# A change to a kernel

A Trainium2 kernel in raw Bass for eight cores. Each change is traced through the code before it is run; then its result is given, and at the end why.

## The inputs

From the reference program:

~~~python
D_MODEL = 1024
BATCH = 8
SEQ = 8192
DEPTH = 1
N_META = 16
BLOCK = 128
PAD = BLOCK - N_META
HG_HEADS = 4
HG_K = 128
HG_V = 128
HG_KW = HG_HEADS * HG_K
HG_VW = HG_HEADS * HG_V
SUB = 16
ATT_HEADS = 8
ATT_KV_HEADS = 2
HEAD_DIM = 64
ATT_QW = ATT_HEADS * HEAD_DIM
ATT_KVW = ATT_KV_HEADS * HEAD_DIM
WINDOW = 128
ROPE_THETA = 10000.0
N_BRANCH = 2
D_FF = ((-(-8 * D_MODEL // 3) + 255) // 256) * 256
EPS = 1e-5
ALPHA = (2.0 * DEPTH) ** 0.25
BETA = (8.0 * DEPTH) ** -0.25
SPLIT_SIZES = (HG_KW, HG_KW, HG_VW, HG_VW, ATT_QW, ATT_KVW, ATT_KVW, N_BRANCH * D_MODEL)
IN_W = sum(SPLIT_SIZES)
kernel_name = "hgrn2_swa_sink_hybrid_deepnorm"
def setup_inputs(seed: int = 0) -> dict:
    key = jax.random.key(seed)
    ks = jax.random.split(key, 18)
    f32 = jnp.float32
    nrm = lambda k, shape, s: jax.random.normal(k, shape, f32) * s
    return {
        "x": nrm(ks[0], (BATCH, SEQ, D_MODEL), 1.0),
        "meta_tokens": nrm(ks[1], (N_META, D_MODEL), 1.0),
        "ln_emb_g": 1.0 + nrm(ks[2], (D_MODEL,), 0.02),
        "ln_emb_b": nrm(ks[3], (D_MODEL,), 0.02),
        "w_in": nrm(ks[4], (DEPTH, D_MODEL, IN_W), D_MODEL ** -0.5),
        "hg_lower_bounds": nrm(ks[5], (DEPTH + 1, HG_KW), 0.1),
        "hg_norm_g": 1.0 + nrm(ks[6], (DEPTH, HG_V), 0.02),
        "attn_sinks": nrm(ks[7], (DEPTH, ATT_HEADS), 0.5),
        "w_branch_hg": nrm(ks[8], (DEPTH, HG_VW, D_MODEL), HG_VW ** -0.5),
        "w_branch_attn": nrm(ks[9], (DEPTH, ATT_QW, D_MODEL), ATT_QW ** -0.5),
        "w_out": nrm(ks[10], (DEPTH, D_MODEL, D_MODEL), BETA * D_MODEL ** -0.5),
        "ln1_g": 1.0 + nrm(ks[11], (DEPTH, D_MODEL), 0.02),
        "ln1_b": nrm(ks[12], (DEPTH, D_MODEL), 0.02),
        "w_ffn_in": nrm(ks[13], (DEPTH, D_MODEL, 2 * D_FF), D_MODEL ** -0.5),
        "w_ffn_out": nrm(ks[14], (DEPTH, D_FF, D_MODEL), BETA * D_FF ** -0.5),
        "ln2_g": 1.0 + nrm(ks[15], (DEPTH, D_MODEL), 0.02),
        "ln2_b": nrm(ks[16], (DEPTH, D_MODEL), 0.02),
    }
~~~

## The kernel

This version passes the check below. Parts that the changes do not touch are left out, as marked.

~~~python
import math
from contextlib import ExitStack
import numpy as np
import concourse.bass as bass
import concourse.mybir as mybir
from concourse.bass_utils import run_bass_kernel_spmd
F32 = mybir.dt.float32
BF16 = mybir.dt.bfloat16
AF = mybir.ActivationFunctionType
ALU = mybir.AluOpType
AX = mybir.AxisListType
D = 1024
SEQ = 8192
NTILES = SEQ // 128 + 1
N_META = 16
PAD = 112
IN_W = 4864
WA = 2816
D_FF = 2816
NJ = D_FF // 128
EPS = 1e-5
ALPHA = 2.0 ** 0.25
NCORES = 8
DMA_SCRATCH = 4096
BASE = 4224
TOP = 229344
class Buf:
    __slots__ = ("name", "w", "r", "lo", "hi", "phase", "met")
    def __init__(self, name, lo=0, hi=0, phase=0):
        self.name = name
        self.w = None
        self.r = []
        self.lo = lo
        self.hi = hi
        self.phase = phase
        self.met = False
class Bank(Buf):
    __slots__ = ("i", "left")
    def __init__(self):
        Buf.__init__(self, "bank")
        self.i = None
        self.left = 0
class Op:
    __slots__ = ("eng", "fn", "deps", "idx", "milestone", "semval", "dma", "dmacount", "reads", "writes",
                 "cost", "part", "left", "after", "ready", "banks", "kb", "tab", "port")
    def __init__(self, eng, fn, dma, reads, writes):
        self.eng = eng
        self.fn = fn
        self.deps = {}
        self.milestone = False
        self.semval = None
        self.dma = dma
        self.dmacount = None
        self.reads = list(reads)
        self.writes = list(writes)
COST = {"pe": 1.73, "act": 0.6, "dve": 0.69, "pool": 0.8, "sp": 0.33}
HOP = 0.15
LAND = 2.0
RATE = {"sp": 250.0, "pool": 190.0}
RING = 2
SPARE = 2
TABLES = ("et", "el", "st")
SWITCH = 1.28
def arrange(ops, slots):
    bufs = {}
    for n, o in enumerate(ops):
        o.idx = n
        o.deps = {}
# ... lines 69 to 84 left out
        o.deps.pop(id(o), None)
        o.left = len(o.deps)
        o.after = []
        o.ready = 0.0
        o.banks = []
        for b in list(o.reads) + list(o.writes):
            if isinstance(b, Bank) and b not in o.banks:
                o.banks.append(b)
                b.left += 1
# ... lines 94 to 96 left out
    for o in ops:
        if o.banks:
            parts[o.part] = parts.get(o.part, 0) + 1
    free = [0.0] * 8
    held = [False] * 8
# ... lines 102 to 109 left out
    out = []
    while len(out) < len(ops):
        oldest = min(parts) if parts else 0
        pick = None
        for e in Sched.ENGS:
            for o in ready[e]:
                at = max(clock[e], o.ready)
                if o.port:
                    at = max(at, port)
                if o.dma is not None and e == "pool":
                    at = max(at, landed[e][-RING])
                need = sum(1 for b in o.banks if b.i is None)
                if need:
                    idle = sorted(free[i] for i in range(8) if not held[i])
                    if len(idle) < need + (0 if o.part == oldest else SPARE):
                        continue
                    at = max(at, idle[need - 1])
                if o.tab is not None and o.tab not in table:
                    at += SWITCH
                key = (at, 0, o.idx)
# ... lines 130 to 134 left out
        for b in o.banks:
            if b.i is None:
                b.i = min((i for i in range(8) if not held[i]), key=lambda i: free[i])
                held[b.i] = True
        if o.tab is not None and o.tab not in table:
            table = [k for k in TABLES if o.tab in k][-1 if o.tab == "e" and table == "st" else 0]
        end = at + o.cost
        clock[e] = end
# ... lines 143 to 159 left out
        if o.banks:
            parts[o.part] -= 1
            if not parts[o.part]:
                del parts[o.part]
    for b in bufs.values():
        b.w = None
# ... lines 166 to 168 left out
        o.reads = [slots[b.i] if isinstance(b, Bank) else b for b in o.reads]
        o.writes = [slots[b.i] if isinstance(b, Bank) else b for b in o.writes]
    return out
class Sched:
    ENGS = ("pe", "act", "dve", "pool", "sp")
    def __init__(self):
        self.ops = []
        self.part = 0
        self.placed = []
        self.dma_counts = {}
    def op(self, eng, fn, reads=(), writes=(), dma=None, cost=None, kb=256, tab=None, port=None):
        o = Op(eng, fn, dma, reads, writes)
        o.kb = kb
        o.tab = tab
        o.port = (eng == "pool" and dma is None) if port is None else port
        o.cost = COST[eng] if cost is None else cost
        o.part = self.part
        for b in list(o.reads) + list(o.writes):
            if b.hi and not b.met:
                b.met = True
                for old in self.placed:
                    if old.phase < b.phase and old.met and old.lo < b.hi and b.lo < old.hi:
                        if old not in o.writes:
                            o.writes.append(old)
        self.ops.append(o)
        return o
    def resolve(self):
        self.dma_counts = {}
        for o in self.ops:
# ... lines 198 to 202 left out
            for b in writes:
                if b.w is not None and id(b.w) not in o.deps:
                    o.deps[id(b.w)] = (b.w, "WAW")
                for r in b.r:
# ... lines 207 to 218 left out
    def _needed(o, d, kind):
        return d.dma is not None or d.eng != o.eng or kind == "RAW" or o.eng != "pe"
    def finalize(self):
# ... lines 222 to 257 left out
        for o in self.ops:
            if o.dma is None and o.milestone:
                cnt[o.eng] += 1
                o.semval = cnt[o.eng]
    def emit(self, nc, block, sems, dma_sems):
        engobj = {"pe": "tensor", "act": "scalar", "dve": "vector", "pool": "gpsimd", "sp": "sync"}
        for eng in self.ENGS:
            myops = [o for o in self.ops if o.eng == eng]
            if not myops:
                continue
            def body(e, myops=myops, eng=eng):
                for o in myops:
                    for d in o.deps:
                        if d.dma is not None:
                            e.wait_ge(dma_sems[d.dma], 16 * d.dmacount)
                        else:
                            e.wait_ge(sems[d.eng], d.semval)
                    inst = o.fn(e)
                    if o.dma is not None:
                        inst.then_inc(dma_sems[o.dma], 16)
                    elif o.milestone:
                        inst.then_inc(sems[eng], 1)
            getattr(block, engobj[eng])(body)
class Region:
    def __init__(self, nc, S, lo, hi, phase):
        self.nc, self.S, self.at, self.hi, self.phase = nc, S, lo, hi, phase
    def one(self, name, shape, dt):
        n = (4 if dt == F32 else 2)
        for s in shape[1:]:
            n *= s
        n = -(-n // 32) * 32
        assert self.at + n <= self.hi, (name, self.at + n - self.hi)
        t = self.nc.alloc_sbuf_tensor_at(name, list(shape), dt, offset=self.at)
        self.lo = self.at
        self.at += n
        return t, self.buf(name)
    def buf(self, name):
        b = Buf(name, self.lo, self.at, self.phase)
        self.S.placed.append(b)
        return b
    def many(self, name, shape, dt, n):
        got = [self.one("%s_%d" % (name, i), shape, dt) for i in range(n)]
        return [t for t, _ in got], [b for _, b in got]
def flat(t):
    return t[:].rearrange("p a b -> p (a b)")
def build(NT=NTILES):
    nc = bass.Bass("TRN2", target_bir_lowering=False, dynamic_dma_scratch_size=DMA_SCRATCH)
    NOUT = (NT - 1) * 128
    def din(name, shape, dt=F32):
        return nc.dram_tensor(name, list(shape), dt, kind="ExternalInput").ap()
# ... lines 308 to 324 left out
    ln2_b = din("ln2_b", [1, D])
    rope_t = din("rope_t", [NTILES * 128, 128])
    cmat = din("cmat", [128, 640])
    out = nc.dram_tensor("y_out", [NOUT, D], F32, kind="ExternalOutput").ap()
    h_d = nc.dram_tensor("h_scr", [NTILES * 128, D], F32, kind="Internal").ap()
    hT_d = nc.dram_tensor("hT_scr", [NTILES, 128, 2048], BF16, kind="Internal").ap()
    oa_d = nc.dram_tensor("oa_scr", [NTILES * 128, D], BF16, kind="Internal").ap()
    h1_d = nc.dram_tensor("h1_scr", [NTILES * 128, D], F32, kind="Internal").ap()
    h1b_d = nc.dram_tensor("h1b_scr", [NTILES * 128, D], BF16, kind="Internal").ap()
    es = ExitStack()
    with es:
        sems = {e: es.enter_context(nc.semaphore("s_" + e)) for e in Sched.ENGS}
        ps = es.enter_context(nc.psum_tensor("ps", [128, 8, 512], F32))
        block = es.enter_context(nc.Block())
        SLOTS = [Buf("bank%d" % i) for i in range(8)]
        S = Sched()
        def psb(b):
            return ps[:, b.i, :]
        def psb16(b):
            return ps[:, b.i, :].bitcast(BF16)
        K = 1024
        R_MID = (BASE, BASE + 64 * K)
        R_A = (BASE + 64 * K, TOP)
        R_B = (BASE + 64 * K, BASE + 147 * K)
        R_F = (BASE + 147 * K, TOP)
        RM = Region(nc, S, BASE, BASE + 64 * K, 0)
# ... lines 351 to 357 left out
        RA = Region(nc, S, R_A[0], R_A[1], 0)
        WBLK = [(512, 512), (1024, 512), (2560, 256), (0, 512), (1536, 512), (2048, 512)]
# ... lines 360 to 364 left out
        hbf, Bhbf = RA.many("hbf", [128, D], BF16, 2)
        hT, BhT = [], []
        for i in range(2):
            t_, b_ = RA.one("hT_%d" % i, [128, 8, 256], BF16)
            hT.append(t_)
            BhT.append([b_, RA.buf("hT_%d_1" % i)])
        rt, Brt = RA.many("rt", [128, 128], F32, 3)
        Gemb, BG = RA.one("Gemb", [128, D], F32)
        Bemb, BB = RA.one("Bemb", [128, D], F32)
# ... lines 374 to 377 left out
        E, BE_ = RA.many("E", [128, 512], F32, 2)
# ... lines 379 to 381 left out
        dec, Bdec = RA.many("dec", [128, 8, 2], F32, 3)
        v_bf, Bv = RA.many("v_bf", [128, 512], BF16, 4)
        A_sb, BA_sb = RA.many("A_sb", [128, 4, 128], BF16, 2)
        gn, Bgn = RA.many("gn", [128, 512], F32, 2)
        sq, Bsq = RA.one("sq", [128, 4, 128], F32)
        T, BT = RA.one("T", [128, 4, 128], F32)
        Sbf, BSbf = RA.many("Sbf", [128, 4, 128], BF16, 2)
        t1, Bt1 = RA.one("t1", [128, 512], F32)
        t2, Bt2 = RA.one("t2", [128, 512], F32)
        oa, Boa = [], []
        for i in range(2):
            t_, b_ = RA.one("oa_%d" % i, [128, D], BF16)
            oa.append(t_)
            Boa.append([b_, RA.buf("oa"), RA.buf("oa")])
        qkr, Bqkr = [], []
        for i in range(2):
            t_, b_ = RA.one("qkr_%d" % i, [128, 640], BF16)
            qkr.append(t_)
            Bqkr.append([b_, RA.buf("qkr")])
        qkT, BqkT = RA.many("qkT", [128, 5, 128], BF16, 3)
        vaug, Bvaug = RA.many("vaug", [128, 2, 65], BF16, 4)
        kTm, BkTm = RA.one("kTm", [128, 32], BF16)
        vm, Bvm = RA.one("vm", [128, 2, 65], BF16)
        Ec, BEc = RA.many("Ec", [128, 2, 512], BF16, 2)
        Ep, BEp = RA.many("Ep", [128, 2, 512], BF16, 2)
        Em, BEm = RA.many("Em", [128, 512], BF16, 2)
        tk1, Btk1 = RA.one("tk1", [128, 128], F32)
        tk2, Btk2 = RA.one("tk2", [128, 128], F32)
        smask, Bsm = RA.one("smask", [128, 512], BF16)
        mask, Bmask = RA.one("mask", [128, 128], BF16)
        Bc = Bmask
        small = {}
        def sm(name, n, k=1):
            got = RA.many(name, [128, n], F32, k)
            return got if k > 1 else (got[0][0], got[1][0])
        nb, Bnb = sm("nb", 8, 2)
        bp, Bbp = sm("bp", 8, 2)
        c2, Bc2 = sm("c2", 4)
        nc2, _ = sm("nc2", 4)
        oc2, _ = sm("oc2", 4)
        lc2, _ = sm("lc2", 4)
        lb, Blb = sm("lb", 8)
        esink, Bes = sm("esink", 8)
        cneg, Bcn = sm("cneg", 4)
        ss, Bss = sm("ss", 4, 2)
        rsn, Brsn = sm("rsn", 4, 2)
        den, Bden = sm("den", 8, 2)
        rden, Brden = sm("rden", 8, 2)
        Dm, BDm = sm("Dm", 4, 2)
        st6, Bst6 = sm("st6", 12, 2)
        mv, Bmv = sm("mv", 2, 2)
        ve, Bve = sm("ve", 1, 2)
        rs, Brs = sm("rs", 1, 2)
        def bc(dst, src):
            return lambda e: e.dma_start(out=dst, in_=src.partition_broadcast(128))
        xs_ = x32[2]
        w_av = {}
        at = 0
        for c0, n in WBLK:
            w_av[c0] = w_a[:, at:at + 8 * n]
            at += 8 * n
        def load_win(c0):
            t = win[c0]
            S.op("pool", lambda e: e.dma_start(out=t[:].rearrange("p a b -> p (a b)"), in_=w_av[c0]),
                 reads=[BB], writes=[Bwin[c0]], dma="wa%d" % c0, cost=0.6, kb=4 * n)
        def load_tile(t):
            i = t % 3
            xb = x32[i]
            if t == 0:
                S.op("pool", lambda e: e.memset(xb[:], 0.0), writes=[Bx32[i]])
                S.op("sp", lambda e: e.dma_start(out=xb[PAD:128, :], in_=meta), reads=[Bx32[i]], writes=[Bx32[i]],
                     dma="x%d" % i, kb=64)
            else:
                S.op("sp", lambda e: e.dma_start(out=xb[:], in_=x[(t - 1) * 128:t * 128, :]), writes=[Bx32[i]],
                     dma="x%d" % i, kb=512)
            S.op("sp", lambda e: e.dma_start(out=rt[i][:], in_=rope_t[t * 128:(t + 1) * 128, :]), writes=[Brt[i]],
                 dma="rt%d" % i, kb=64)
        load_tile(0)
        S.op("sp", lambda e: e.dma_start(out=xs_[:, 0:640], in_=cmat), writes=[Bx32[2]], dma="c0", kb=384)
        S.op("sp", lambda e: e.dma_start(out=lb[:], in_=hg_lb), writes=[Blb], dma="c1", kb=8)
        S.op("sp", bc(Gemb[:], ln_emb_g), writes=[BG], dma="c3", kb=512)
        S.op("sp", bc(Bemb[:], ln_emb_b), writes=[BB], dma="c4", kb=512)
        S.op("sp", bc(esink[:], sinks), writes=[Bes], dma="c2", kb=8)
        for c0, n in WBLK[:3]:
            load_win(c0)
        S.op("dve", lambda e: e.tensor_copy(out=mask[:], in_=xs_[:, 0:128]), reads=[Bx32[2]], writes=[Bc])
        S.op("dve", lambda e: e.tensor_copy(out=smask[:], in_=xs_[:, 128:640]), reads=[Bx32[2]], writes=[Bsm])
        S.op("dve", lambda e: e.memset(cneg[:], -0.5), writes=[Bcn])
        S.op("dve", lambda e: e.tensor_tensor(out=c2[:], in0=lb[:, 0:4], in1=lb[:, 4:8], op=ALU.subtract),
             reads=[Blb], writes=[Bc2])
        S.op("act", lambda e: e.activation(out=c2[:], in_=c2[:], func=AF.Tanh, scale=0.5), reads=[Bc2], writes=[Bc2], tab="t")
        S.op("dve", lambda e: e.tensor_scalar(out=c2[:], in0=c2[:], scalar1=-0.25, scalar2=0.25, op0=ALU.mult,
                                              op1=ALU.add), reads=[Bc2], writes=[Bc2])
        S.op("dve", lambda e: e.tensor_scalar(out=nc2[:], in0=c2[:], scalar1=-1.0, scalar2=None, op0=ALU.mult),
             reads=[Bc2], writes=[Bc2])
        S.op("dve", lambda e: e.tensor_scalar(out=oc2[:], in0=c2[:], scalar1=-1.0, scalar2=1.0, op0=ALU.mult,
                                              op1=ALU.add), reads=[Bc2], writes=[Bc2])
        S.op("act", lambda e: e.activation(out=lc2[:], in_=c2[:], func=AF.Ln), reads=[Bc2], writes=[Bc2], cost=0.2, tab="l")
        S.op("act", lambda e: e.activation(out=esink[:], in_=esink[:], func=AF.Exp), reads=[Bes], writes=[Bes], tab="e")
        S.op("pool", lambda e: e.memset(T[:], 0.0), writes=[BT])
        for i in range(2):
            S.op("dve", (lambda e, i=i: e.memset(Em[i][:], 0.0)), writes=[BEm[i]])
        for i in range(4):
            S.op("dve", (lambda e, i=i: e.memset(vaug[i][:], 1.0)), writes=[Bvaug[i]])
        S.op("dve", lambda e: e.memset(dec[2][:], 1.0), writes=[Bdec[2]])
        S.op("dve", lambda e: e.memset(kTm[:], 0.0), writes=[BkTm])
        S.op("dve", lambda e: e.memset(zt[:], 0.0), writes=[Bzt])
        S.op("dve", lambda e: e.memset(vm[:], 0.0), writes=[Bvm])
        def turn(dst, src, reads, writes, name, kb):
            S.op("sp", lambda e: e.dma_start_transpose(out=dst, in_=src), reads=reads, writes=writes, dma=name, kb=kb)
        def layer_norm(k, b, Bb, G, BGt, Bt, BBt, eps, cn, Bcnt, sets):
            st, Bst, m, Bm, v_, Bv_, r, Br = sets
            def f(e):
                e.bn_stats(out=st[:, 0:6], in_=b[:, 0:512])
                return e.bn_stats(out=st[:, 6:12], in_=b[:, 512:1024])
            S.op("dve", f, reads=[Bb], writes=[Bst], cost=1.4)
            S.op("dve", lambda e: e.bn_aggr(out=m[:], in_=st[:]), reads=[Bst], writes=[Bm], cost=0.2)
            S.op("pool", lambda e: e.tensor_scalar(out=v_[:], in0=m[:, 1:2], scalar1=eps, scalar2=None, op0=ALU.add),
                 reads=[Bm], writes=[Bv_], cost=0.25)
            S.op("pool", lambda e: e.tensor_tensor(out=r[:], in0=v_[:], in1=cn, op=ALU.pow), reads=[Bv_, Bcnt],
                 writes=[Br], cost=0.58)
            S.op("dve", lambda e: e.scalar_tensor_tensor(out=b[:], in0=b[:], scalar=m[:, 0:1], in1=G[:],
                                                         op0=ALU.subtract, op1=ALU.mult),
                 reads=[Bb, Bm, BGt], writes=[Bb], cost=1.28, port=True)
            S.op("dve", lambda e: e.scalar_tensor_tensor(out=b[:], in0=b[:], scalar=r[:, 0:1], in1=Bt[:],
                                                         op0=ALU.mult, op1=ALU.add),
                 reads=[Bb, Br, BBt], writes=[Bb], cost=1.28, port=True)
        Bhd = [Buf("hd%d" % t) for t in range(NT)]
        BhTd = [Buf("hTd%d" % t) for t in range(NT)]
        BoTd = [Buf("oTd%d" % t) for t in range(NT)]
        Bh1d = [Buf("h1d%d" % t) for t in range(NT)]
        Bh1Td = [Buf("h1Td%d" % t) for t in range(NT)]
        def norm_tile(t, hb, slot):
            i, i2 = t % 3, t % 2
            xb = x32[i]
            layer_norm(i2, xb, Bx32[i], Gemb, BG, Bemb, BB, EPS, cneg[:, 0:1], Bcn,
                       (st6[i2], Bst6[i2], mv[i2], Bmv[i2], ve[i2], Bve[i2], rs[i2], Brs[i2]))
            if t > 0:
                S.op("sp", lambda e: e.dma_start(out=h_d[t * 128:(t + 1) * 128, :], in_=xb[:]), reads=[Bx32[i]],
                     writes=[Bhd[t]], dma="hs%d" % i, kb=512)
            S.op("act", lambda e: e.copy(out=hbf[i2][:], in_=xb[:]), reads=[Bx32[i]], writes=[Bhbf[i2]], cost=1.06)
            turn(hT[hb][:, :, slot * 128:(slot + 1) * 128], hbf[i2][:], [Bhbf[i2]], [BhT[hb][slot]],
                 "hT%d" % i2, 400)
        def head_proj(hb, nt, c0, hp, bk):
            n = nt * 128
            def f(e):
                inst = None
                for j in range(2):
                    col = (2 * hp + j) * 128
                    for c in range(8):
                        inst = e.matmul(psb(bk)[:, j * n:(j + 1) * n], win[c0][:, c, col:col + 128],
                                        hT[hb][:, c, 0:n], start=(c == 0), stop=(c == 7))
                return inst
            S.op("pe", f, reads=BhT[hb][0:nt] + [Bwin[c0]], writes=[bk], cost=0.95 * nt)
        def tok_proj(hb, slot, c0, n, bk):
            def f(e):
                inst = None
                for c in range(8):
                    inst = e.matmul(psb(bk)[:, 0:n], hT[hb][:, c, slot * 128:(slot + 1) * 128], win[c0][:, c, 0:n],
                                    start=(c == 0), stop=(c == 7))
                return inst
            S.op("pe", f, reads=[BhT[hb][slot], Bwin[c0]], writes=[bk], cost=1.73 * n / 512)
        def rec_prep(p, tiles):
            nt = len(tiles)
            hb = p % 2
            n2 = 2 * nt * 128
            g4 = 4 * nt
            d3 = p % 3
            for hp in range(2):
                bk = Bank()
                head_proj(hb, nt, 512, hp, bk)
                S.op("act", (lambda e, bk=bk, hp=hp: e.activation(
                    out=thf[hb][:, hp * n2:(hp + 1) * n2], in_=psb(bk)[:, 0:n2], func=AF.Tanh, scale=-0.5)),
                     reads=[bk], writes=[Bthf[hb]], tab="t")
            if p == 0:
                v4 = thf[hb][:, 0:2 * n2].rearrange("p (h t) -> p h t", h=4)
                S.op("dve", lambda e: e.memset(v4[:, :, 0:PAD], -1.0), reads=[Bthf[hb]], writes=[Bthf[hb]])
            n = nt * 128
            g2 = 2 * nt
            def three(a):
                return a.rearrange("p (g s) -> p g s", s=128)
            bE = [Bank(), Bank()]
            for hp in range(2):
# ... lines 565 to 567 left out
                def ln_fn(e, hp=hp, bk=bk):
                    inst = None
                    for j in range(2):
                        hh = 2 * hp + j
                        inst = e.activation(out=psb(bk)[:, j * n:(j + 1) * n], in_=thf[hb][:, hh * n:(hh + 1) * n],
                                            func=AF.Ln, scale=nc2[:, hh:hh + 1], bias=oc2[:, hh:hh + 1])
                    return inst
# ... lines 575 to 582 left out
                S.op("dve", (lambda e, gs=gs, mid=mid, hp=hp: e.tensor_tensor(
                    out=bp[hb][:, gs].rearrange("p (h t) -> p h t", t=nt),
                    in0=mid.rearrange("p (h t) a -> p h (t a)", t=nt),
                    in1=lc2[:, 2 * hp:2 * hp + 2].unsqueeze(2).to_broadcast([128, 2, nt]), op=ALU.add)),
                     reads=[Blnf[hp], Bc2], writes=[Bbp[hb]], cost=0.1)
                def e_fn(e, hp=hp):
                    inst = None
                    for g in range(g2):
                        a = slice(g * 128, (g + 1) * 128)
                        inst = e.activation(out=E[hp][:, a], in_=lnf[:, hp * n2 + g * 128:hp * n2 + (g + 1) * 128],
                                            func=AF.Exp, bias=nb[hb][:, hp * g2 + g:hp * g2 + g + 1])
                    return inst
                S.op("act", e_fn, reads=[Blnf[hp], Bnb[hb]], writes=[BE_[hp]], cost=0.32 * g2, tab="e")
                def en_fn(e, hp=hp):
                    inst = None
                    for g in range(g2):
                        a = slice(g * 128, (g + 1) * 128)
                        inst = e.activation(out=psb(bE[hp])[:, a],
                                            in_=lnf[:, hp * n2 + g * 128:hp * n2 + (g + 1) * 128],
                                            func=AF.Exp, scale=-1.0, bias=bp[hb][:, hp * g2 + g:hp * g2 + g + 1])
                    return inst
# ... lines 604 to 609 left out
                S.op("dve", (lambda e, hp=hp, gs=gs: e.scalar_tensor_tensor(
                    out=kx[hb][:, gs, :], in0=three(thf[hb][:, hp * n2:(hp + 1) * n2]), scalar=1.0,
                    in1=three(psb(bE[hp])[:, 0:n2]), op0=ALU.add, op1=ALU.mult)),
                     reads=[Bthf[hb], bE[hp]], writes=[Bkx[hb]])
            turn(kxT[hb][:, 0:g4, :], flat(kx[hb])[:, 0:g4 * 128], [Bkx[hb]], [BkxT[hb]], "kxT%d" % hb, 400)
            if p == 0:
                return
            for hp in range(2):
                gs = slice(hp * g2, (hp + 1) * g2)
                bk = Bank()
                head_proj(hb, nt, 0, hp, bk)
                S.op("act", (lambda e, bk=bk: e.activation(out=psb(bk)[:, 0:n2], in_=psb(bk)[:, 0:n2],
                                                           func=AF.Silu)), reads=[bk], writes=[bk], tab="s")
                S.op("dve", (lambda e, bk=bk, hp=hp, gs=gs: e.tensor_tensor(
                    out=qs[hb][:, gs, :], in0=three(psb(bk)[:, 0:n2]), in1=three(E[hp][:, 0:n2]), op=ALU.mult)),
                     reads=[bk, BE_[hp]], writes=[Bqs[hb]])
        def value_proj(p, t, slot):
            bk = Bank()
            tok_proj(p % 2, slot, 1024, 512, bk)
            S.op("act", lambda e: e.copy(out=v_bf[t % 4][:], in_=psb(bk)), reads=[bk], writes=[Bv[t % 4]])
        def gate_proj(p, t, slot):
            bk = Bank()
            i2 = t % 2
            tok_proj(p % 2, slot, 1536, 512, bk)
            S.op("act", lambda e: e.activation(out=gn[i2][:], in_=psb(bk), func=AF.Silu), reads=[bk],
                 writes=[Bgn[i2]], tab="s")
        def rope(t, bk, nh, dst, Bdst, u1, Bu1, u2, Bu2):
            r = rt[t % 3]
            def src():
                return psb(bk)[:, 0:nh * 64].rearrange("p (h d) -> p h d", d=64)
            u1v = u1[:, 0:nh * 64].rearrange("p (h d) -> p h d", d=64)
            def ordered(u):
                return u[:].rearrange("p (a j d) -> p a j d", a=2, j=4) if nh == 8 else u[:, 0:128]
            S.op("dve", lambda e: e.tensor_tensor(out=u1v, in0=src(),
                                                  in1=r[:, 0:64].unsqueeze(1).to_broadcast([128, nh, 64]),
                                                  op=ALU.mult),
                 reads=[bk, Brt[t % 3]], writes=[Bu1], cost=0.16 + 0.067 * nh)
            S.op("dve", lambda e: e.tensor_tensor(
                out=u2[:, 0:nh * 64].rearrange("p (h a d) -> p h a d", a=2, d=32),
                in0=psb(bk)[:, 0:nh * 64].rearrange("p (h a d) -> p h a d", a=2, d=32)[:, :, ::-1, :],
                in1=r[:, 64:128].rearrange("p (a d) -> p a d", a=2).unsqueeze(1).to_broadcast([128, nh, 2, 32]),
                op=ALU.mult),
                 reads=[bk, Brt[t % 3]], writes=[Bu2], cost=0.16 + 0.067 * nh)
            S.op("pool", lambda e: e.tensor_tensor(out=dst, in0=ordered(u1), in1=ordered(u2), op=ALU.add),
                 reads=[Bu1, Bu2], writes=[Bdst], cost=0.2 + 0.12 * nh)
        def keys(p, t, slot):
            i4 = t % 4
            bk = Bank()
            tok_proj(p % 2, slot, 2560, 256, bk)
            i2, i3 = t % 2, t % 3
            rope(t, bk, 2, qkr[i2][:, 512:640], Bqkr[i2][1], tk1, Btk1, tk2, Btk2)
            S.op("act", lambda e: e.copy(out=vaug[i4][:, :, 0:64],
                                         in_=psb(bk)[:, 128:256].rearrange("p (g d) -> p g d", d=64)),
                 reads=[bk], writes=[bk, Bvaug[i4]], cost=0.28)
            if t == 0:
                turn(qkT[0][:, 4:5, :], qkr[0][:, 512:640], [Bqkr[0][1]], [BqkT[0]], "qkT0", 100)
                S.op("dve", lambda e: e.tensor_copy(out=kTm[:, 0:16], in_=qkT[0][:, 4, PAD:128]), reads=[BqkT[0]],
                     writes=[BkTm])
                for g in range(2):
                    S.op("sp", (lambda e, g=g: e.dma_start(out=vm[32 * g:32 * g + 16, g, :],
                                                           in_=vaug[0][PAD:128, g, :])),
                         reads=[Bvaug[0], Bvm], writes=[Bvm], dma="vm%d" % g, kb=8)
        def queries(p, t, slot):
            bk = Bank()
            tok_proj(p % 2, slot, 2048, 512, bk)
            i2, i3 = t % 2, t % 3
            rope(t, bk, 8, qkr[i2][:, 0:512].rearrange("p (j a d) -> p a j d", a=2, d=64), Bqkr[i2][0],
                 t1, Bt1, t2, Bt2)
            turn(qkT[i3][:], qkr[i2][:], Bqkr[i2], [BqkT[i3]], "qkT%d" % i3, 300)
        def recur(p, t, slot, nt):
            hb, i2, i4 = p % 2, t % 2, t % 4
            vb = v_bf[i4]
            def gi(hh):
                return hh * nt + slot
            dn = dec[p % 3][:, 0:4 * nt, :].rearrange("p (h t) c -> p h t c", t=nt)[:, :, slot, :]
            if slot == 0:
                np_ = 1 if p <= 1 else 2
                pv = dec[(p - 1) % 3][:, 0:4 * np_, :].rearrange("p (h t) c -> p h t c", t=np_)[:, :, np_ - 1, :]
            else:
                pv = dec[p % 3][:, 0:4 * nt, :].rearrange("p (h t) c -> p h t c", t=nt)[:, :, slot - 1, :]
            S.op("pool", lambda e: e.tensor_tensor(out=Dm[i2][:].unsqueeze(2), in0=dn[:, :, 0:1], in1=pv[:, :, 1:2],
                                                   op=ALU.mult),
# ... lines 692 to 699 left out
                def a_fn(e):
                    inst = None
                    for hh in range(4):
                        kh, qh, c = kx[hb][:, gi(hh), :], qs[hb][:, gi(hh), :], hh * 128
                        e.matmul(psb(bA)[0:64, c:c + 64], kh[:, 0:64], qh[:, 0:64], start=True, stop=True)
                        e.matmul(psb(bA)[64:128, c:c + 64], zt[:], qh[:, 0:64], start=True, stop=True)
                        inst = e.matmul(psb(bA)[:, c + 64:c + 128], kh, qh[:, 64:128], start=True, stop=True)
                    return inst
# ... lines 708 to 713 left out
                def o1_fn(e):
                    inst = None
                    for hh in range(4):
                        inst = e.matmul(psb(bO)[:, hh * 128:(hh + 1) * 128], A_sb[i2][:, hh, :],
                                        vb[:, hh * 128:(hh + 1) * 128], start=(hh == 0), stop=False,
                                        skip_group_check=True)
                    return inst
                S.op("pe", o1_fn, reads=[BA_sb[i2], Bv[i4]], writes=[bO], cost=0.23)
                def o2_fn(e):
                    inst = None
                    for hh in range(4):
                        inst = e.matmul(psb(bO)[:, hh * 128:(hh + 1) * 128], qs[hb][:, gi(hh), :],
                                        Sbf[i2][:, hh, :], start=False, stop=(hh == 3), skip_group_check=True)
                    return inst
                S.op("pe", o2_fn, reads=[Bqs[hb], BSbf[i2]], writes=[bO], cost=0.23)
            bP = Bank()
            def p_fn(e):
                inst = None
                for hh in range(4):
                    inst = e.matmul(psb(bP)[:, hh * 128:(hh + 1) * 128], kxT[hb][:, gi(hh), :],
                                    vb[:, hh * 128:(hh + 1) * 128], start=True, stop=True)
                return inst
            S.op("pe", p_fn, reads=[BkxT[hb], Bv[i4]], writes=[bP], cost=0.23)
            S.op("dve", lambda e: e.tensor_tensor(out=flat(T), in0=flat(T), in1=psb(bP), op=ALU.add),
                 reads=[BT, bP], writes=[BT])
            if t == 0:
                return
            S.op("act", lambda e: e.activation(out=flat(sq), in_=psb(bO), func=AF.Square), reads=[bO],
                 writes=[bO, Bsq])
            S.op("dve", lambda e: e.tensor_tensor(out=gn[i2][:], in0=psb(bO), in1=gn[i2][:], op=ALU.mult),
# ... lines 744 to 751 left out
            S.op("pool", lambda e: e.tensor_tensor(out=oa[i2][:, 0:512].rearrange("p (h v) -> p h v", h=4),
# ... lines 753 to 755 left out
                 cost=1.05)
        def attend(t):
            i2, i4, p4 = t % 2, t % 4, (t - 1) % 4
            i3, p3 = t % 3, (t - 1) % 3
            qT2 = flat(qkT[i3])[:, 0:512]
            def scores(kk, Bk, Et, BEt, which):
                b0, b1 = Bank(), Bank()
                def f(e):
                    e.matmul(psb(b0), kk[0:64, :], qT2[0:64, :], start=True, stop=True)
                    return e.matmul(psb(b1), kk[64:128, :], qT2[64:128, :], start=True, stop=True)
                S.op("pe", f, reads=[Bk, BqkT[i3]], writes=[b0, b1], cost=0.33)
                for g, b in ((0, b0), (1, b1)):
                    S.op("act", (lambda e, g=g, b=b: e.activation(out=Et[:, g, :], in_=psb(b), func=AF.Exp,
                                                                  scale=0.125)), reads=[b], writes=[BEt], tab="e")
                Ev = Et[:].rearrange("p g (j q) -> p (g j) q", q=128)
                pat, base, mul = ([[0, 8], [1, 128]], 0, -1) if which == "cur" else ([[0, 8], [-1, 128]], -1, 1)
                S.op("pool", lambda e: e.affine_select(out=Ev, in_=Ev, pattern=pat, compare_op=ALU.is_ge, fill=0.0,
                                                       base=base, channel_multiplier=mul),
                     reads=[BEt], writes=[BEt], cost=1.1)
            has_prev = t >= 2
            if has_prev:
                scores(qkT[p3][:, 4, :], BqkT[p3], Ep[i2], BEp[i2], "prev")
            scores(qkT[i3][:, 4, :], BqkT[i3], Ec[i2], BEc[i2], "cur")
            bm = Bank()
            def m_fn(e):
                e.matmul(psb(bm)[0:32, :], kTm[0:64, :], qT2[0:64, :], start=True, stop=True)
                return e.matmul(psb(bm)[32:64, :], kTm[64:128, :], qT2[64:128, :], start=True, stop=True)
            S.op("pe", m_fn, reads=[BkTm, BqkT[i3]], writes=[bm], cost=0.33)
            S.op("act", lambda e: e.activation(out=Em[i2][0:64, :], in_=psb(bm)[0:64, :], func=AF.Exp, scale=0.125),
                 reads=[bm], writes=[BEm[i2]], tab="e")
            bo = [Bank(), Bank()]
            def pv_fn(e):
                inst = None
                for h8 in range(8):
                    g, j = h8 // 4, h8 % 4
                    o_ap = psb(bo[g])[:, j * 65:(j + 1) * 65]
                    js = slice(j * 128, (j + 1) * 128)
                    e.matmul(o_ap, Ec[i2][:, g, js], vaug[i4][:, g, :], start=True, stop=False)
                    if has_prev:
                        e.matmul(o_ap, Ep[i2][:, g, js], vaug[p4][:, g, :], start=False, stop=False)
                    inst = e.matmul(o_ap, Em[i2][:, js], vm[:, g, :], start=False, stop=True)
                return inst
            S.op("pe", pv_fn, reads=[BEc[i2], BEm[i2], Bvaug[i4], Bvm] + ([BEp[i2], Bvaug[p4]] if has_prev else []),
                 writes=bo, cost=0.8)
            for g in range(2):
                def ov(g=g):
                    return psb(bo[g])[:, 0:260].rearrange("p (j d) -> p j d", d=65)
                S.op("dve", (lambda e, ov=ov, g=g: e.tensor_tensor(
                    out=den[i2][:, 4 * g:4 * g + 4].unsqueeze(2), in0=ov()[:, :, 64:65],
                    in1=esink[:, 4 * g:4 * g + 4].unsqueeze(2), op=ALU.add)),
                     reads=[bo[g], Bes], writes=[Bden[i2]], cost=0.16)
            S.op("dve", lambda e: e.reciprocal(out=rden[i2][:], in_=den[i2][:]), reads=[Bden[i2]],
                 writes=[Brden[i2]], cost=0.2)
            for g in range(2):
                def ov(g=g):
                    return psb(bo[g])[:, 0:260].rearrange("p (j d) -> p j d", d=65)
                S.op("dve", (lambda e, ov=ov, g=g: e.tensor_tensor(
                    out=oa[i2][:, 512 + 256 * g:768 + 256 * g].rearrange("p (j d) -> p j d", d=64), in0=ov()[:, :, 0:64],
                    in1=rden[i2][:, 4 * g:4 * g + 4].unsqueeze(2).to_broadcast([128, 4, 64]), op=ALU.mult)),
                     reads=[bo[g], Brden[i2]], writes=[Boa[i2][1 + g]], cost=0.43)
        def branch_out(t):
            i2 = t % 2
            S.op("sp", lambda e: e.dma_start(out=oa_d[t * 128:(t + 1) * 128, :], in_=oa[i2][:]), reads=Boa[i2],
                 writes=[BoTd[t]], dma="oas%d" % i2)
        def mid_weights(k):
            gate = [Bhd[2 * k + 1]]
            if k < 8:
                S.op("pool", lambda e: e.dma_start(out=wg[k][:].rearrange("p a b c -> p (a b c)"), in_=w_g[k]),
                     reads=gate, writes=[Bwg[k]], dma="wg%d" % k, cost=0.6, kb=1024)
            else:
                t_, b_, src = ((wbh, Bwbh, w_bhg), (wba, Bwba, w_batt), (wo, Bwo, w_out))[k - 8]
                S.op("pool", lambda e: e.dma_start(out=flat(t_), in_=src), reads=gate, writes=[b_],
                     dma="wm%d" % k, cost=0.6, kb=4096 if t_ is wo else 2048)
        pairs = [[0]] + [[t, t + 1] for t in range(1, NT, 2)]
        loaded = [0]
        def prefetch(p):
            if p < len(pairs):
                for t in pairs[p]:
                    if t > loaded[0]:
                        load_tile(t)
                        loaded[0] = t
        prefetch(1)
        for c0, n in WBLK[3:]:
            load_win(c0)
        for p, tiles in enumerate(pairs):
            nt = len(tiles)
            S.part = 4 * p
            prefetch(p)
            for s, t in enumerate(tiles):
                norm_tile(t, p % 2, s)
            if p > 0:
                S.op("sp", (lambda e, p=p: e.dma_start(out=hT_d[p], in_=flat(hT[p % 2]))), reads=BhT[p % 2],
                     writes=[BhTd[p]], dma="hTs%d" % (p % 2), kb=512)
            S.part = 4 * p + 1
            rec_prep(p, tiles)
            for s, t in enumerate(tiles):
                S.part = 4 * p + 2 + s
                value_proj(p, t, s)
                keys(p, t, s)
                if t > 0:
                    queries(p, t, s)
                    gate_proj(p, t, s)
                recur(p, t, s, nt)
                if t > 0:
                    attend(t)
                    branch_out(t)
            if 4 <= p < 15:
                mid_weights(p - 4)
        RB = Region(nc, S, R_B[0], R_B[1], 1)
        hTg, BhTg = [], []
        oTg, BoTg = [], []
        for i in range(2):
            t_, b_ = RB.one("hTg_%d" % i, [128, 2, 8, 256], BF16)
            hTg.append(t_)
            BhTg.append([b_, RB.buf("hTg")])
            t_, b_ = RB.one("oTg_%d" % i, [128, 8, 512], BF16)
            oTg.append(t_)
            BoTg.append([b_])
        G1, BG1 = RB.one("G1", [128, D], F32)
        B1, BB1 = RB.one("B1", [128, D], F32)
        ng, Bng = RB.one("ng", [128, 1], F32)
        cnb, Bcnb = RB.one("cnb", [128, 1], F32)
        th, Bth = RB.many("th", [128, 512], BF16, 4)
        m1, Bm1 = RB.many("m1", [128, 512], BF16, 2)
        rr, Brr = RB.many("rr", [128, 512], F32, 2)
        mT, BmT = RB.many("mT", [128, 8, 512], BF16, 2)
        hin, Bhin = RB.many("hin", [128, D], F32, 3)
        h1b, Bh1b = RB.many("h1b", [128, D], BF16, 2)
        sets1 = []
        for i in range(2):
            a = RB.one("st6b_%d" % i, [128, 12], F32)
            b = RB.one("mvb_%d" % i, [128, 2], F32)
            c = RB.one("veb_%d" % i, [128, 1], F32)
            d = RB.one("rsb_%d" % i, [128, 1], F32)
            sets1.append(a + b + c + d)
        P0 = 4 * len(pairs) + 4
        S.part = P0
        tiles2 = list(range(1, NT))
        groups = [tiles2[i:i + 4] for i in range(0, len(tiles2), 4)]
        def load_mid(g):
            gi = g % 2
            for k in range(2):
                S.op("sp", (lambda e, k=k: e.dma_start(out=hTg[gi][:, k, :, :].rearrange("p c q -> p (c q)"),
                                                       in_=hT_d[2 * g + 1 + k])),
                     reads=[BhTd[2 * g + 1 + k]], writes=[BhTg[gi][k]], dma="hTg%d_%d" % (gi, k), kb=512)
            t0 = groups[g][0] * 128
            S.op("sp", lambda e: e.dma_start_transpose(out=oTg[gi][:], in_=oa_d[t0:t0 + 512, :]),
                 reads=[BoTd[t] for t in groups[g]], writes=BoTg[gi], dma="oTg%d" % gi, kb=1800)
        def load_hin(t):
            i = t % 3
            S.op("sp", lambda e: e.dma_start(out=hin[i][:], in_=h_d[t * 128:(t + 1) * 128, :]), reads=[Bhd[t]],
                 writes=[Bhin[i]], dma="hin%d" % i, kb=512)
        S.op("sp", bc(G1[:], ln1_g), writes=[BG1], dma="c5", kb=512)
        S.op("sp", bc(B1[:], ln1_b), writes=[BB1], dma="c6", kb=512)
        S.op("sp", lambda e: e.dma_start(out=ng[:], in_=hg_ng), writes=[Bng], dma="c7", kb=8)
        load_mid(0)
        S.op("dve", lambda e: e.memset(cnb[:], -0.5), writes=[Bcnb])
        S.op("dve", lambda e: e.tensor_scalar(out=flat(wbh), in0=flat(wbh), scalar1=ng[:, 0:1], scalar2=None,
                                              op0=ALU.mult), reads=[Bwbh, Bng], writes=[Bwbh],
             cost=2.3)
        RF = Region(nc, S, R_F[0], R_F[1], 1)
        wfi, Bwfi, wfo, Bwfo = [], [], [], []
        NEARLY = 18
        for j in range(NEARLY):
            t_, b_ = RF.one("wfi%d" % j, [128, 2, 8, 128], BF16)
            wfi.append(t_)
            Bwfi.append(b_)
        def load_wfi(j, behind):
            S.op("pool", lambda e: e.dma_start(out=wfi[j][:].rearrange("p a b c -> p (a b c)"), in_=w_fi[j]),
                 reads=behind, writes=[Bwfi[j]], dma="wf%d" % j, cost=0.6, kb=1024)
        def merge_group(g):
            gi = g % 2
            def gate(d, k, tb, Btb):
                bk = Bank()
                def f(e):
                    inst = None
                    for c in range(8):
                        inst = e.matmul(psb(bk), wg[d][:, k, c, :], hTg[gi][:, :, c, :], start=(c == 0),
                                        stop=(c == 7))
                    return inst
                S.op("pe", f, reads=BhTg[gi] + [Bwg[d]], writes=[bk])
                S.op("act", lambda e: e.activation(out=tb[:], in_=psb(bk), func=AF.Tanh, scale=0.5), reads=[bk],
                     writes=[Btb], tab="t")
            def branch(d, w, Bw, c0, bk):
                def f(e):
                    inst = None
                    for c in range(4):
                        inst = e.matmul(psb(bk), w[:, c, d * 128:(d + 1) * 128], oTg[gi][:, c0 + c, :],
                                        start=(c == 0), stop=(c == 3))
                    return inst
                S.op("pe", f, reads=BoTg[gi] + [Bw], writes=[bk], cost=0.87)
# ... lines 947 to 963 left out
        def out_tile(g, k, t):
# ... lines 965 to 967 left out
            def f(e):
                inst = None
                for n in range(2):
                    for c in range(8):
                        inst = e.matmul(psb(pp[n]), mT[gi][:, c, k * 128:(k + 1) * 128],
                                        wo[:, c, n * 512:(n + 1) * 512], start=(c == 0), stop=(c == 7))
                return inst
# ... lines 975 to 980 left out
            layer_norm(0, r, Bhin[i], G1, BG1, B1, BB1, EPS / (ALPHA * ALPHA), cnb[:, 0:1], Bcnb, sets1[i2])
            S.op("sp", lambda e: e.dma_start(out=h1_d[t * 128:(t + 1) * 128, :], in_=r[:]), reads=[Bhin[i]],
                 writes=[Bh1d[t]], dma="h1o%d" % i, kb=512)
            S.op("act", lambda e: e.copy(out=h1b[i2][:], in_=r[:]), reads=[Bhin[i]], writes=[Bh1b[i2]], cost=1.06)
            S.op("sp", lambda e: e.dma_start(out=h1b_d[t * 128:(t + 1) * 128, :], in_=h1b[i2][:]), reads=[Bh1b[i2]],
                 writes=[Bh1Td[t]], dma="h1bo%d" % i2)
        for g in range(len(groups)):
            S.part = P0 + 2 * g
            if g + 1 < len(groups):
                load_mid(g + 1)
            merge_group(g)
            S.part = P0 + 2 * g + 1
            for k, t in enumerate(groups[g]):
                load_hin(t)
                out_tile(g, k, t)
                at = 4 * g + k - 6
                if at >= 0 and at % 3 == 0 and at // 3 < NEARLY:
                    load_wfi(at // 3, [Bh1d[t - 1]])
        P1 = P0 + 2 * len(groups)
        S.part = P1
        RW = Region(nc, S, R_MID[0], R_MID[1], 2)
        for j in range(NEARLY, NJ):
# ... lines 1003 to 1009 left out
        RC = Region(nc, S, R_B[0], R_B[1], 2)
# ... lines 1011 to 1025 left out
        def load_group(g):
            gi = g % 2
            t0 = groups[g][0] * 128
            S.op("sp", lambda e: e.dma_start_transpose(out=hTf[gi][:], in_=h1b_d[t0:t0 + 512, :]),
                 reads=[Bh1Td[t] for t in groups[g]], writes=[BhTf[gi]], dma="hTf%d" % gi, kb=1800)
        def load_h1(t):
            i = t % 3
            S.op("sp", lambda e: e.dma_start(out=h1in[i][:], in_=h1_d[t * 128:(t + 1) * 128, :]), reads=[Bh1d[t]],
                 writes=[Bh1in[i]], dma="h1in%d" % i, kb=512)
        def ffn_in(g, j):
# ... lines 1036 to 1038 left out
                def f(e, k=k, bk=bk):
                    inst = None
                    for c in range(8):
                        inst = e.matmul(psb(bk), wfi[j][:, k, c, :], hTf[gi][:, c, :], start=(c == 0),
                                        stop=(c == 7))
                    return inst
# ... lines 1045 to 1052 left out
        def ffn_out(t, k):
# ... lines 1054 to 1057 left out
                def f(e, n=n):
                    inst = None
                    for j in range(NJ):
                        inst = e.matmul(psb(pp[n]), gT[j][:, k * 128:(k + 1) * 128],
                                        wfo[j][:, n * 512:(n + 1) * 512], start=(j == 0), stop=(j == NJ - 1))
                    return inst
# ... lines 1064 to 1068 left out
            layer_norm(0, r, Bh1in[i], G2, BG2, B2, BB2, EPS / (ALPHA * ALPHA), cn2[:, 0:1], Bcn2, sets2[i2])
            S.op("sp", lambda e: e.dma_start(out=out[(t - 1) * 128:t * 128, :], in_=r[:]), reads=[Bh1in[i]],
                 dma="out%d" % i, kb=512)
        load_group(0)
        for j in range(NEARLY, NJ):
            load_wfi(j, [])
        for j in range(NJ):
            S.op("pool", (lambda e, j=j: e.dma_start(out=wfo[j][:], in_=w_fo[j])), writes=[Bwfo[j]],
                 dma="wo%d" % j, cost=0.6, kb=512)
        S.op("sp", bc(G2[:], ln2_g), writes=[BG2], dma="c8", kb=512)
        S.op("sp", bc(B2[:], ln2_b), writes=[BB2], dma="c9", kb=512)
        S.op("dve", lambda e: e.memset(cn2[:], -0.5), writes=[Bcn2])
        for g in range(len(groups)):
            S.part = P1 + 2 * g
            if g + 1 < len(groups):
                load_group(g + 1)
            for j in range(NJ):
                ffn_in(g, j)
            S.part = P1 + 2 * g + 1
            for k, t in enumerate(groups[g]):
                load_h1(t)
                ffn_out(t, k)
        S.ops = arrange(S.ops, SLOTS)
        S.finalize()
        dsems = {k: es.enter_context(nc.semaphore("d_" + k)) for k in S.dma_counts}
        S.emit(nc, block, sems, dsems)
        def sp_end(e):
            for k, v in S.dma_counts.items():
                e.wait_ge(dsems[k], 16 * v)
        block.sync(sp_end)
    return nc
def _const_tables():
# ... lines 1101 to 1105 left out
    sin = np.sin(ang).astype(np.float32)
    rope_t = np.concatenate([cos, cos, -sin, sin], axis=1).astype(np.float32)
    s = np.arange(128)
    upper = (s[:, None] <= s[None, :]).astype(np.float32)
    steps = np.broadcast_to((np.arange(512) % 128 != 0).astype(np.float32)[None, :], (128, 512))
    cmat = np.ascontiguousarray(np.concatenate([upper, steps], axis=1).astype(np.float32))
    return rope_t, cmat
def _in_maps(inputs, cores):
    rope_t, cmat = _const_tables()
    f = lambda a: np.ascontiguousarray(np.asarray(a, dtype=np.float32))
    def rows(w):
        return w.reshape(-1, 128, w.shape[-1]).transpose(1, 0, 2)
# ... lines 1118 to 1124 left out
    shared = {
# ... lines 1126 to 1141 left out
        "ln2_b": f(inputs["ln2_b"]).reshape(1, D),
        "rope_t": rope_t,
        "cmat": cmat,
    }
    xs = np.asarray(inputs["x"], dtype=np.float32)
    return [dict(shared, x=np.ascontiguousarray(xs[b])) for b in cores]
def kernel(**inputs):
    nc = build(NTILES)
    in_maps = _in_maps(inputs, list(range(NCORES)))
    res = run_bass_kernel_spmd(nc, in_maps, core_ids=list(range(NCORES)))
    return np.stack([np.asarray(r["y_out"], dtype=np.float32) for r in res.results], axis=0)
~~~

## The check

Each version is built for the chip and then run in the instruction-level simulator with its race detector on. The run must end, and the outputs must be finite and agree with the reference within bounds. A version can fail by a data race, a semaphore race, a deadlock, NaN or inf, wrong values, a read of memory that it has not written, or a refusal by the build. The simulator fills memory that was never written with NaN and refuses most reads of bytes that still belong to an earlier tile.

## Change 1, to the kernel above

~~~diff
--- before.py
+++ after.py
@@ -454,9 +454,14 @@
             else:
                 S.op("sp", lambda e: e.dma_start(out=xb[:], in_=x[(t - 1) * 128:t * 128, :]), writes=[Bx32[i]],
                      dma="x%d" % i, kb=512)
-            S.op("sp", lambda e: e.dma_start(out=rt[i][:], in_=rope_t[t * 128:(t + 1) * 128, :]), writes=[Brt[i]],
-                 dma="rt%d" % i, kb=64)
+        def load_rope(t):
+            i = t % 3
+            if t < NT:
+                S.op("sp", lambda e: e.dma_start(out=rt[i][:], in_=rope_t[t * 128:(t + 1) * 128, :]),
+                     writes=[Brt[i]], dma="rt%d" % i, kb=64)
         load_tile(0)
+        load_rope(0)
+        load_rope(1)
         S.op("sp", lambda e: e.dma_start(out=xs_[:, 0:640], in_=cmat), writes=[Bx32[2]], dma="c0", kb=384)
         S.op("sp", lambda e: e.dma_start(out=lb[:], in_=hg_lb), writes=[Blb], dma="c1", kb=8)
         S.op("sp", bc(Gemb[:], ln_emb_g), writes=[BG], dma="c3", kb=512)
@@ -837,28 +842,36 @@
         prefetch(1)
         for c0, n in WBLK[3:]:
             load_win(c0)
+        def norm_pair(p):
+            if p < len(pairs):
+                for s, t in enumerate(pairs[p]):
+                    norm_tile(t, p % 2, s)
+                if p > 0:
+                    S.op("sp", (lambda e, p=p: e.dma_start(out=hT_d[p], in_=flat(hT[p % 2]))), reads=BhT[p % 2],
+                         writes=[BhTd[p]], dma="hTs%d" % (p % 2), kb=512)
+                prefetch(p + 1)
+        def tile(p, t, s, nt):
+            value_proj(p, t, s)
+            keys(p, t, s)
+            if t > 0:
+                queries(p, t, s)
+                gate_proj(p, t, s)
+            recur(p, t, s, nt)
+            if t > 0:
+                attend(t)
+                branch_out(t)
+            load_rope(t + 2)
+        norm_pair(0)
+        rec_prep(0, pairs[0])
         for p, tiles in enumerate(pairs):
-            nt = len(tiles)
-            S.part = 4 * p
-            prefetch(p)
             for s, t in enumerate(tiles):
-                norm_tile(t, p % 2, s)
-            if p > 0:
-                S.op("sp", (lambda e, p=p: e.dma_start(out=hT_d[p], in_=flat(hT[p % 2]))), reads=BhT[p % 2],
-                     writes=[BhTd[p]], dma="hTs%d" % (p % 2), kb=512)
-            S.part = 4 * p + 1
-            rec_prep(p, tiles)
-            for s, t in enumerate(tiles):
-                S.part = 4 * p + 2 + s
-                value_proj(p, t, s)
-                keys(p, t, s)
-                if t > 0:
-                    queries(p, t, s)
-                    gate_proj(p, t, s)
-                recur(p, t, s, nt)
-                if t > 0:
-                    attend(t)
-                    branch_out(t)
+                S.part = 4 * p + s
+                if s == min(0, len(tiles) - 1):
+                    norm_pair(p + 1)
+                tile(p, t, s, len(tiles))
+                if s == min(0, len(tiles) - 1) and p + 1 < len(pairs):
+                    S.part = 4 * p + s + 1
+                    rec_prep(p + 1, pairs[p + 1])
             if 4 <= p < 15:
                 mid_weights(p - 4)
         RB = Region(nc, S, R_B[0], R_B[1], 1)
~~~

### Trace

1. The diff, hunk by hunk.
- `load_tile`: the `rt[i]` DMA leaves it, so only `x32[t % 3]` on `x%d` stays.
- New `load_rope(t)`: same DMA into `rt[t % 3]`, semaphore `rt%d`, guarded by `t < NT`. Calls for 0 and 1 follow `load_tile(0)`.
- New `norm_pair(p)`: `norm_tile` for each tile, the `hT_d[p]` store on `hTs%d`, then `prefetch(p + 1)`. It touches `x32`, `hbf`, `hT`, the statistics buffers and `h_d`.
- New `tile(p, t, s, nt)`: the old per-tile body plus `load_rope(t + 2)`.
- The main loop: `norm_pair(0)` and `rec_prep(0)` run first. Then at `s == 0` of pair p come `norm_pair(p + 1)`, the tile and `rec_prep(p + 1)`. `S.part` becomes `4 * p + s`, with `4 * p + 1` for the preparation.

2. Emission order by hand, with NT = 65 and pairs [0], [1,2], ..., [63,64], numbered 0 to 32.
- Start: norm 0, prep 0.
- p=0 (`min(0, 0)` is 0): norm pair 1, tile 0, prep 1.
- p=1: norm pair 2, tile 1, prep 2, tile 2.
- p=16: norm pair 17, tile 31, prep 17, tile 32.
- p=32: `norm_pair(33)` is stopped by `if p < len(pairs)`, tile 63, no prep because of `p + 1 < len(pairs)`, tile 64.
Every pair is normalised once and prepared once, before its tiles.

3. Rope tables. Who writes `rt[t % 3]` before tile t reads it? Tiles 0 and 1 use the two early loads. Tile 0's end loads 2 into `rt[2]`; tile 1's end loads 3 into `rt[0]`, last read by tile 0; tile 31's end loads 33 into `rt[0]`, last read by tile 30 (30 % 3 = 0). Tile 62 loads 64; tiles 63 and 64 ask for 65 and 66 and are stopped by `if t < NT`. Each load declares `writes=[Brt[i]]`, and `rope` declares `reads=[bk, Brt[t % 3]]`, so the read follows the load and the next load follows the read. Successive DMAs on `rt%d` write the same buffer and are therefore ordered, so counts on one semaphore do not mix.

4. Input buffers. `prefetch(1)` before the loop loads tiles 1 and 2 into `x32[1]` and `x32[2]`. `x32[2]` held `cmat`, but the copies to `mask` and `smask` are earlier and declare `reads=[Bx32[2]]`. `norm_pair(0)` then calls `prefetch(1)` again, a no-op under `if t > loaded[0]`. `norm_pair(1)` normalises 1 and 2 and prefetches 3 into `x32[0]` and 4 into `x32[1]`. Could the load of 4 overwrite tile 1 before it is stored? The `h_d` store and the `hbf` copy both declare `reads=[Bx32[i]]` and precede the load, so it waits on them. Tile 64 is prefetched by `norm_pair(31)` and normalised by `norm_pair(32)`. No input load is missing.

5. `hT`. `norm_pair(p + 1)` writes `hT[(p + 1) % 2]`, while both tiles of pair p read `hT[p % 2]`. The previous user of the written half is pair p-1, whose last tile comes earlier in the list, with `tok_proj` declaring `reads=[BhT[hb][slot], ...]`. The `hT_d` store declares `reads=BhT[p % 2]` too, so the next transposes into that half wait for it, which also orders consecutive increments of `hTs%d`. The semaphores `hT%d` are keyed by `t % 2` although destinations differ: transpose t+2 reads `hbf[t % 2]`, whose refill waits for transpose t. Both are therefore ordered. All these transposes stay on the SP queue; the Trainium skill's "DMA: Bandwidth & Descriptors" describes the corruption as one between two descriptor streams, and only one exists here.

6. Does preparing pair p+1 before tile 2 of pair p destroy what that tile needs? `recur` reads `kx[hb]`, `qs[hb]` and `kxT[hb]` with `hb = p % 2`; the preparation writes the other half. The other half's last readers, pair p-1, precede it. `thf`, `nb` and `bp` also go by `hb`. `E`, and `lnf` with its buffers `Blnf[hp]`, are not split by pair. Their printed readers, `e_fn`, `en_fn` and the `qs` product, all sit inside `rec_prep`. Parts of `recur` are left out (the scaling, the masking and the output tail), so no further reader is assumed.

7. Decay buffers need three pairs. Tile slot 1 reads `dec[p % 3]` only; slot 0 reads `dec[p % 3]` and `dec[(p - 1) % 3]`. Preparation p+1 writes `dec[(p + 1) % 3]`, a third index. At p=0, slot 0 reads `dec[2]`, set by the memset to 1.0; `rec_prep(2)` is the first preparation to replace it and comes after tile 1. At p=1, slot 0 reads `dec[0]` with `np_ = 1`, filled by `rec_prep(0)`, and `rec_prep(3)` comes only after tile 3. The three slots cover the lookahead exactly.

8. Order-dependent state across tiles: `T`, `Sbf`, `vaug[t % 4]`, `qkT[t % 3]`, `gn[t % 2]` and `oa[t % 2]` are touched only by tile bodies, and those still run 0, 1, 2, ..., 64. `qkT[p3]` for tile t holds t-1, unchanged. No order moved here.

9. Banks and parts. Part values run 0, 0, 1, 4, 5, 5, 8, ...: non-decreasing, and P0 = 4*33+4 = 136 exceeds 129. So no op of an older part depends on a younger one. Now `rec_prep(p + 1)` and tile (p, 1) share a part and may both take the last banks, since the oldest part skips `SPARE`. Can they hold all eight and wait on each other? Printed preparation banks drain through act and vector ops that take no further bank themselves, though the `qs` product also waits for `E`, hence for the bank of `ln_fn`. In the tile, `bO` waits for `gn`, hence for one bank for `gate_proj`; `scores` and `pv_fn` take two at once while holding none. A closed cycle likely does not form in the printed ops. Parts of `arrange` are left out, including what it does when nothing can be picked; the printed emission order follows the placed list.

10. Mid weights and later phases. `mid_weights(p - 4)` reads `Bhd[2 * k + 1]`, k up to 10, so tile 21 at p=14, normalised long before. The phase 1 buffers are first used after all phase 0 ops, so `placed` still adds the overlapping old buffers. `BhTd[p]` for p = 1 to 32 is still written once each. No SBUF or semaphore name is added.

11. Weighing. The riskiest new access is `rec_prep(p + 1)` running ahead of the second tile of pair p, closed by `hb = p % 2` and `d3 = p % 3` against the `dec[p % 3]` read. Next is the shared part number for banks, which likely closes on the chains traced. No fault was found; the forecast is a pass, with the remaining doubt in the unprinted parts of `recur` and `arrange`.

Verdict before the run: it passes the check (chance of passing: 88 in 100).

### Result

The version passed the check. It also gave the right result on a Trainium2 chip.

## Why change 1 passed

A near version read memory that it had not written, or went out of bounds:

~~~text
RuntimeError: Attempt to read data for sbuf tensor hT_0_66 (id: 28) accessed memory that's partially uninitialized
~~~

From that version to this one:

~~~diff
--- before.py
+++ after.py
@@ -867,5 +867,5 @@
             for s, t in enumerate(tiles):
                 S.part = 4 * p + s
-                if s == min(1, len(tiles) - 1):
+                if s == min(0, len(tiles) - 1):
                     norm_pair(p + 1)
                 tile(p, t, s, len(tiles))
~~~

The deciding rule comes from the code: `rec_prep(p + 1)` must be listed after `norm_pair(p + 1)`. `head_proj` declares `reads=BhT[hb][0:nt]`, and an op listed earlier cannot take a dependency on a write listed later. In the passing version both calls are tied to the first tile. The line `if s == min(0, len(tiles) - 1):` puts `norm_pair(p + 1)` ahead of `tile(...)`, and `rec_prep(p + 1, ...)` comes behind that tile.

The near version tests `min(1, len(tiles) - 1)` for the norm and, by the printed lines, still prepares at `s == 0`. Pair 0 has one tile, so norm 1 still precedes prep 1. At p=1 the order becomes tile 1, prep 2, norm 2, tile 2. Prep 2 then reads `hT[0][:, c, 0:n]` with n = 256, while pair 0 filled only columns 0 to 127 of each `[8, 256]` row. The message, a read of `hT_0_66` that is "partially uninitialized", fits that half-written buffer; it does not name the instruction, so `head_proj` for pair 2 is the likely reader. From p=2 on, the near version's prep would find the tiles of pair p-1 in the buffer: likely finite and wrong, not run. The lookahead itself holds because `hb` alternates and `dec[(p + 1) % 3]` is a slot that no tile of pair p reads. The version was also right on the chip.

The trace in hindsight. The forecast was right. Step 2 decided it: "norm pair 2, tile 1, prep 2, tile 2" is the order that the near version breaks. It concluded only that each pair is prepared "before its tiles"; that norm must precede prep went unsaid, and step 5 tested overwriting in `hT`, not a first read of its unwritten half. Step 8 is false in "touched only by tile bodies": setup also writes `T` and all four `vaug` with memsets, which is harmless. Step 6's list of printed readers is short by one: the op that writes `bp` declares `reads=[Blnf[hp], Bc2]`; it too sits in `rec_prep`, so the conclusion stands. Step 7's "need three pairs" says too much: by the printed lines only the slot 0 tile reads `dec[(p - 1) % 3]`, and `rec_prep(p + 1)` is listed behind that tile, so three slots are enough but are not shown to be the least. The other numbers recount correctly, including P0 = 136 against a last part of 129. Steps 6 and 9 leaned on left-out parts of `recur`, `rec_prep` and `arrange`; the pass settles those doubts for this program in the simulator, and the chip run gave the right result.

To carry over. When a software-pipelining change moves a producer call and a consumer call for the next pair into the same loop, list the calls that the loop makes at the first full-size pair and check that the producer comes first for every slot the consumer reads, since a smaller first pair leaves part of the buffer unwritten.
